# Reordering of Activation and Vector engine work around the first output projection, the start of the HGRN2 level loop and the memory pre-norm

A Trainium2 kernel in raw Bass, reviewed for correctness before it was run.

## The reference

~~~python
import math
import jax, jax.numpy as jnp
from jax import lax
import numpy as np
D_MODEL = 1024
BATCH = 1
SEQ = 256
DEPTH = 1
CHUNK = 64
RET_HEADS = 4
RET_HEAD_DIM = D_MODEL // 8
RET_WIDTH = RET_HEADS * RET_HEAD_DIM
POOL_WINDOWS = (2, 4, 8, 16)
POOL_GROUPS = len(POOL_WINDOWS)
POOL_GROUP_DIM = D_MODEL // 8
POOL_WIDTH = POOL_GROUPS * POOL_GROUP_DIM
MIX_WIDTH = RET_WIDTH + POOL_WIDTH
IN_WIDTH = 4 * RET_WIDTH + POOL_WIDTH
D_FF = ((8 * D_MODEL // 3 + 127) // 128) * 128
CONV_WIDTH = 3
ROPE_BASE = 10000.0
LN_EPS = 1e-5
RMS_EPS = 1e-6
DEEPNORM_ALPHA = (2.0 * DEPTH) ** 0.25
DEEPNORM_BETA = (8.0 * DEPTH) ** -0.25
def _layernorm(x, g, b):
    xf = x.astype(jnp.float32)
    mu = jnp.mean(xf, axis=-1, keepdims=True)
    var = jnp.mean(jnp.square(xf - mu), axis=-1, keepdims=True)
    y = (xf - mu) * lax.rsqrt(var + LN_EPS) * g.astype(jnp.float32) + b.astype(jnp.float32)
    return y.astype(x.dtype)
def _rope(t):
    s, dh = t.shape[1], t.shape[-1]
    inv_freq = ROPE_BASE ** (-jnp.arange(0, dh, 2, dtype=jnp.float32) / dh)
    ang = jnp.arange(s, dtype=jnp.float32)[:, None] * inv_freq[None, :]
    cos = jnp.cos(ang)[None, :, None, :]
    sin = jnp.sin(ang)[None, :, None, :]
    tf = t.astype(jnp.float32)
    t1, t2 = tf[..., : dh // 2], tf[..., dh // 2:]
    return jnp.concatenate([t1 * cos - t2 * sin, t1 * sin + t2 * cos], axis=-1)
def _retention(q, k, v):
    b, s, h, dh = q.shape
    nc = s // CHUNK
    log_gamma = jnp.log(1.0 - 2.0 ** (-5.0 - jnp.arange(h, dtype=jnp.float32)))
    idx = jnp.arange(CHUNK, dtype=jnp.float32)
    inner_decay = jnp.exp(log_gamma[:, None, None] * jnp.abs(idx[:, None] - idx[None, :]))
    q_decay = jnp.exp(log_gamma[None, :] * (idx[:, None] + 1.0))
    k_decay = jnp.exp(log_gamma[None, :] * (CHUNK - 1.0 - idx[:, None]))
    chunk_decay = jnp.exp(log_gamma * CHUNK)
    qc = q.reshape(b, nc, CHUNK, h, dh)
    kc = k.reshape(b, nc, CHUNK, h, dh)
    vc = v.reshape(b, nc, CHUNK, h, dh)
    scores = jnp.einsum('bnihd,bnjhd->bnhij', qc, kc) * inner_decay[None, None]
    inner = jnp.einsum('bnhij,bnjhe->bnihe', scores, vc)
    def step(state, inp):
        q_n, k_n, v_n = inp
        cross = jnp.einsum('bihd,bhde->bihe', q_n * q_decay[None, :, :, None], state)
        new_state = state * chunk_decay[None, :, None, None] + jnp.einsum(
            'bjhd,bjhe->bhde', k_n * k_decay[None, :, :, None], v_n)
        return new_state, cross
    state0 = jnp.zeros((b, h, dh, dh), jnp.float32)
    xs = (jnp.moveaxis(qc, 1, 0), jnp.moveaxis(kc, 1, 0), jnp.moveaxis(vc, 1, 0))
    _, cross = lax.scan(step, state0, xs)
    out = inner + jnp.moveaxis(cross, 0, 1)
    return out.reshape(b, s, h, dh)
def _pool_mixer(p, w_pool, pool_scale):
    b, s, _ = p.shape
    pf = p.astype(jnp.float32).reshape(b, s, POOL_GROUPS, POOL_GROUP_DIM)
    cs = jnp.cumsum(pf, axis=1)
    pos = jnp.arange(1, s + 1, dtype=jnp.float32)
    outs = []
    for gi, w in enumerate(POOL_WINDOWS):
        c = cs[:, :, gi]
        prev = jnp.pad(c, ((0, 0), (w, 0), (0, 0)))[:, :s]
        mean = (c - prev) / jnp.minimum(pos, float(w))[None, :, None]
        outs.append(mean - pf[:, :, gi])
    pooled = jnp.stack(outs, axis=2).astype(p.dtype)
    y = jnp.einsum('bsgc,gcd->bsgd', pooled, w_pool).reshape(b, s, POOL_WIDTH)
    return y * pool_scale
def _conv_ffn(x, w_up, conv_w, conv_b, w_down):
    s = x.shape[1]
    u = x @ w_up
    val, gate = u[..., :D_FF], u[..., D_FF:]
    gp = jnp.pad(gate, ((0, 0), (CONV_WIDTH - 1, 0), (0, 0)))
    h = conv_b + sum(gp[:, j:j + s] * conv_w[j] for j in range(CONV_WIDTH))
    return (jax.nn.silu(h) * val) @ w_down
def first_inputs(seed: int = 0) -> dict:
    key = jax.random.key(seed)
    ks = jax.random.split(key, 20)
    f32 = jnp.float32
    L = DEPTH
    x = jax.random.normal(ks[0], (BATCH, SEQ, D_MODEL), f32)
    sd = D_MODEL ** -0.5
    w_qk = jax.random.normal(ks[1], (L, D_MODEL, 2 * RET_WIDTH), f32) * sd
    w_v = jax.random.normal(ks[2], (L, D_MODEL, RET_WIDTH), f32) * sd * DEEPNORM_BETA
    w_g = jax.random.normal(ks[3], (L, D_MODEL, RET_WIDTH), f32) * sd
    w_p = jax.random.normal(ks[4], (L, D_MODEL, POOL_WIDTH), f32) * sd * DEEPNORM_BETA
    w_in = jnp.concatenate([w_qk, w_v, w_g, w_p], axis=-1)
    w_pool = jax.random.normal(ks[5], (L, POOL_GROUPS, POOL_GROUP_DIM, POOL_GROUP_DIM), f32) * POOL_GROUP_DIM ** -0.5
    pool_scale = 1.0 + 0.1 * jax.random.normal(ks[6], (L, POOL_WIDTH), f32)
    w_out = jax.random.normal(ks[7], (L, MIX_WIDTH, D_MODEL), f32) * MIX_WIDTH ** -0.5 * DEEPNORM_BETA
    ln1_g = 1.0 + 0.05 * jax.random.normal(ks[8], (L, D_MODEL), f32)
    ln1_b = 0.02 * jax.random.normal(ks[9], (L, D_MODEL), f32)
    w_up = jax.random.normal(ks[10], (L, D_MODEL, 2 * D_FF), f32) * sd * DEEPNORM_BETA
    conv_w = jax.random.normal(ks[11], (L, CONV_WIDTH, D_FF), f32) * CONV_WIDTH ** -0.5
    conv_b = 0.02 * jax.random.normal(ks[12], (L, D_FF), f32)
    w_down = jax.random.normal(ks[13], (L, D_FF, D_MODEL), f32) * D_FF ** -0.5 * DEEPNORM_BETA
    ln2_g = 1.0 + 0.05 * jax.random.normal(ks[14], (L, D_MODEL), f32)
    ln2_b = 0.02 * jax.random.normal(ks[15], (L, D_MODEL), f32)
    return {"x": x, "w_in": w_in, "w_pool": w_pool, "pool_scale": pool_scale, "w_out": w_out,
            "ln1_g": ln1_g, "ln1_b": ln1_b, "w_up": w_up, "conv_w": conv_w, "conv_b": conv_b,
            "w_down": w_down, "ln2_g": ln2_g, "ln2_b": ln2_b}
def first_block(x, w_in, w_pool, pool_scale, w_out, ln1_g, ln1_b, w_up, conv_w, conv_b,
              w_down, ln2_g, ln2_b):
    b, s, _ = x.shape
    for l in range(DEPTH):
        proj = x @ w_in[l]
        q, k, v, g, p = jnp.split(proj, [RET_WIDTH, 2 * RET_WIDTH, 3 * RET_WIDTH, 4 * RET_WIDTH], axis=-1)
        q = _rope(q.reshape(b, s, RET_HEADS, RET_HEAD_DIM))
        k = _rope(k.reshape(b, s, RET_HEADS, RET_HEAD_DIM)) * (RET_HEAD_DIM ** -0.5)
        v = v.reshape(b, s, RET_HEADS, RET_HEAD_DIM).astype(jnp.float32)
        ret = _retention(q, k, v)
        ret = ret * lax.rsqrt(jnp.mean(jnp.square(ret), axis=-1, keepdims=True) + RMS_EPS)
        ret = ret.reshape(b, s, RET_WIDTH).astype(x.dtype) * jax.nn.silu(g)
        pool = _pool_mixer(p, w_pool[l], pool_scale[l])
        mix = jnp.concatenate([ret, pool], axis=-1) @ w_out[l]
        x = _layernorm(DEEPNORM_ALPHA * x + mix, ln1_g[l], ln1_b[l])
        ffn = _conv_ffn(x, w_up[l], conv_w[l], conv_b[l], w_down[l])
        x = _layernorm(DEEPNORM_ALPHA * x + ffn, ln2_g[l], ln2_b[l])
    return x
Q_BLOCK = 128
HG_HEADS = 8
HG_DK = 128
HG_DV = D_MODEL // HG_HEADS
HG_KW = HG_HEADS * HG_DK
HG_VW = HG_HEADS * HG_DV
FOX_HEADS = 8
FOX_DH = 128
FOX_W = FOX_HEADS * FOX_DH
MEM_LEN = 256
MEM_HEADS = 4
MEM_DH = D_MODEL // MEM_HEADS
D_FF_2 = 2816
N_BRANCH = 2
EPS = 1e-6
IN_SPLITS = [HG_KW, HG_KW, HG_VW, HG_VW, FOX_W, FOX_W, FOX_W, FOX_HEADS, N_BRANCH * D_MODEL]
IN_COLS = sum(IN_SPLITS)
IN_OFFSETS = list(np.cumsum(IN_SPLITS)[:-1])
def rmsnorm(x, g):
    x32 = x.astype(jnp.float32)
    y = x32 * lax.rsqrt(jnp.mean(x32 * x32, axis=-1, keepdims=True) + EPS)
    return (y * g.astype(jnp.float32)).astype(x.dtype)
def swiglu(h, w_in, w_down):
    gate, up = jnp.split(h @ w_in, 2, axis=-1)
    return (jax.nn.silu(gate) * up) @ w_down
def hgrn2_chunkwise(q, f_logit, inp, lb):
    B, S = q.shape[0], q.shape[1]
    n = S // CHUNK
    f = lb + (1.0 - lb) * jax.nn.sigmoid(f_logit.astype(jnp.float32))
    logf = jnp.log(f)
    k = 1.0 - f
    q = jax.nn.silu(q.astype(jnp.float32))
    inp = inp.astype(jnp.float32)
    def to_chunks(t):
        return t.reshape(B, n, CHUNK, t.shape[2], t.shape[3]).transpose(1, 0, 3, 2, 4)
    qc, kc, ic = to_chunks(q), to_chunks(k), to_chunks(inp)
    bc = jnp.cumsum(to_chunks(logf), axis=3)
    mask = jnp.tril(jnp.ones((CHUNK, CHUNK), dtype=bool))[:, :, None]
    def step(state, xs):
        qt, kt, it, bt = xs
        diff = bt[:, :, :, None, :] - bt[:, :, None, :, :]
        decay = jnp.exp(jnp.where(mask, diff, -jnp.inf))
        a = jnp.einsum('bhtd,bhsd,bhtsd->bhts', qt, kt, decay)
        o_intra = jnp.einsum('bhts,bhsv->bhtv', a, it)
        o_inter = jnp.einsum('bhtd,bhdv->bhtv', qt * jnp.exp(bt), state)
        b_last = bt[:, :, -1:, :]
        new_state = jnp.exp(b_last[:, :, 0, :])[..., None] * state + jnp.einsum(
            'bhsd,bhsv->bhdv', kt * jnp.exp(b_last - bt), it)
        return new_state, o_intra + o_inter
    s0 = jnp.zeros((B, q.shape[2], HG_DK, HG_DV), jnp.float32)
    _, o = lax.scan(step, s0, (qc, kc, ic, bc))
    return o.transpose(1, 0, 3, 2, 4).reshape(B, S, HG_VW)
def fox_attention(q, k, v, f_logit):
    B, S, H, dh = q.shape
    n_blk = S // Q_BLOCK
    scale = 1.0 / math.sqrt(dh)
    c = jnp.cumsum(jax.nn.log_sigmoid(f_logit.astype(jnp.float32)), axis=1).transpose(0, 2, 1)
    k32 = k.astype(jnp.float32)
    v32 = v.astype(jnp.float32)
    qb = q.astype(jnp.float32).reshape(B, n_blk, Q_BLOCK, H, dh).transpose(1, 0, 3, 2, 4)
    cb = c.reshape(B, H, n_blk, Q_BLOCK).transpose(2, 0, 1, 3)
    kpos = jnp.arange(S)
    def block(args):
        qi, ci, blk = args
        s = jnp.einsum('bhqd,bkhd->bhqk', qi, k32) * scale
        s = s + ci[..., None] - c[:, :, None, :]
        qpos = blk * Q_BLOCK + jnp.arange(Q_BLOCK)
        s = jnp.where(kpos[None, :] <= qpos[:, None], s, -jnp.inf)
        p = jax.nn.softmax(s, axis=-1)
        return jnp.einsum('bhqk,bkhd->bqhd', p, v32)
    o = lax.map(block, (qb, cb, jnp.arange(n_blk)))
    return o.transpose(1, 0, 2, 3, 4).reshape(B, S, H * dh)
def mem_cross_attention(h, mem_n, w_mq, w_mkv, w_mo):
    B, S, _ = h.shape
    q = (h @ w_mq).reshape(B, S, MEM_HEADS, MEM_DH).astype(jnp.float32)
    k, v = jnp.split(mem_n @ w_mkv, 2, axis=-1)
    k = k.reshape(B, MEM_LEN, MEM_HEADS, MEM_DH).astype(jnp.float32)
    v = v.reshape(B, MEM_LEN, MEM_HEADS, MEM_DH).astype(jnp.float32)
    s = jnp.einsum('bqhd,bkhd->bhqk', q, k) * (1.0 / math.sqrt(MEM_DH))
    p = jax.nn.softmax(s, axis=-1)
    o = jnp.einsum('bhqk,bkhd->bqhd', p, v).reshape(B, S, D_MODEL).astype(h.dtype)
    return o @ w_mo
def second_inputs(seed: int = 0) -> dict:
    key = jax.random.key(seed)
    ks = iter(jax.random.split(key, 40))
    f32 = jnp.float32
    def w(shape, fan_in):
        return jax.random.normal(next(ks), shape, f32) * (fan_in ** -0.5)
    def gain(shape):
        return 1.0 + 0.05 * jax.random.normal(next(ks), shape, f32)
    L, D = DEPTH, D_MODEL
    return {
        "x": jax.random.normal(next(ks), (BATCH, SEQ, D), f32),
        "mem": jax.random.normal(next(ks), (BATCH, MEM_LEN, D), f32),
        "ffn1_pre_g": gain((L, D)),
        "ffn1_w_in": w((L, D, 2 * D_FF_2), D),
        "ffn1_w_down": w((L, D_FF_2, D), D_FF_2),
        "ffn1_post_g": gain((L, D)),
        "mix_pre_g": gain((L, D)),
        "w_in": w((L, D, IN_COLS), D),
        "hg_lb_logits": 0.5 * jax.random.normal(next(ks), (L + 1, HG_HEADS, HG_DK), f32),
        "hg_norm_g": gain((L, HG_VW)),
        "fox_f_bias": 1.0 + 0.5 * jax.random.normal(next(ks), (L, FOX_HEADS), f32),
        "w_branch_a": w((L, HG_VW, D), HG_VW),
        "w_branch_b": w((L, FOX_W, D), FOX_W),
        "b_gate": 0.02 * jax.random.normal(next(ks), (L, N_BRANCH * D), f32),
        "w_out": w((L, D, D), D),
        "mix_post_g": gain((L, D)),
        "mem_pre_g": gain((L, D)),
        "mem_kv_g": gain((L, D)),
        "w_mq": w((L, D, D), D),
        "w_mkv": w((L, D, 2 * D), D),
        "w_mo": w((L, D, D), D),
        "mem_post_g": gain((L, D)),
        "ffn2_pre_g": gain((L, D)),
        "ffn2_w_in": w((L, D, 2 * D_FF_2), D),
        "ffn2_w_down": w((L, D_FF_2, D), D_FF_2),
        "ffn2_post_g": gain((L, D)),
    }
def second_block(x, mem, ffn1_pre_g, ffn1_w_in, ffn1_w_down, ffn1_post_g,
              mix_pre_g, w_in, hg_lb_logits, hg_norm_g, fox_f_bias,
              w_branch_a, w_branch_b, b_gate, w_out, mix_post_g,
              mem_pre_g, mem_kv_g, w_mq, w_mkv, w_mo, mem_post_g,
              ffn2_pre_g, ffn2_w_in, ffn2_w_down, ffn2_post_g):
    B, S, D = x.shape
    lb_all = jnp.cumsum(jax.nn.softmax(hg_lb_logits.astype(jnp.float32), axis=0), axis=0)
    for l in range(DEPTH):
        h = rmsnorm(x, ffn1_pre_g[l])
        x = x + 0.5 * rmsnorm(swiglu(h, ffn1_w_in[l], ffn1_w_down[l]), ffn1_post_g[l])
        h = rmsnorm(x, mix_pre_g[l])
        q_a, f_a, i_a, g_a, q_b, k_b, v_b, f_b, gates = jnp.split(h @ w_in[l], IN_OFFSETS, axis=-1)
        o_a = hgrn2_chunkwise(q_a.reshape(B, S, HG_HEADS, HG_DK),
                              f_a.reshape(B, S, HG_HEADS, HG_DK),
                              i_a.reshape(B, S, HG_HEADS, HG_DV), lb_all[l])
        o_a = rmsnorm(o_a.astype(x.dtype), hg_norm_g[l]) * jax.nn.silu(g_a)
        y_a = o_a @ w_branch_a[l]
        o_b = fox_attention(q_b.reshape(B, S, FOX_HEADS, FOX_DH),
                            k_b.reshape(B, S, FOX_HEADS, FOX_DH),
                            v_b.reshape(B, S, FOX_HEADS, FOX_DH),
                            f_b + fox_f_bias[l])
        y_b = o_b.astype(x.dtype) @ w_branch_b[l]
        gate = jax.nn.sigmoid((gates + b_gate[l]).astype(jnp.float32)).reshape(B, S, N_BRANCH, D)
        y = (gate[:, :, 0] * y_a.astype(jnp.float32) + gate[:, :, 1] * y_b.astype(jnp.float32)).astype(x.dtype)
        x = x + rmsnorm(y @ w_out[l], mix_post_g[l])
        h = rmsnorm(x, mem_pre_g[l])
        mem_n = rmsnorm(mem, mem_kv_g[l])
        x = x + rmsnorm(mem_cross_attention(h, mem_n, w_mq[l], w_mkv[l], w_mo[l]), mem_post_g[l])
        h = rmsnorm(x, ffn2_pre_g[l])
        x = x + 0.5 * rmsnorm(swiglu(h, ffn2_w_in[l], ffn2_w_down[l]), ffn2_post_g[l])
    return x
def setup_inputs(seed=0):
    out = dict(first_inputs(seed))
    for name, value in second_inputs(seed + 1).items():
        if name != "x":
            out[name + "_2"] = value
    return out
def reference(
    x, w_in, w_pool, pool_scale, w_out, ln1_g, ln1_b, w_up, conv_w, conv_b, w_down, ln2_g,
    ln2_b, mem_2, ffn1_pre_g_2, ffn1_w_in_2, ffn1_w_down_2, ffn1_post_g_2, mix_pre_g_2, w_in_2,
    hg_lb_logits_2, hg_norm_g_2, fox_f_bias_2, w_branch_a_2, w_branch_b_2, b_gate_2, w_out_2,
    mix_post_g_2, mem_pre_g_2, mem_kv_g_2, w_mq_2, w_mkv_2, w_mo_2, mem_post_g_2, ffn2_pre_g_2,
    ffn2_w_in_2, ffn2_w_down_2, ffn2_post_g_2,
):
    x = first_block(
        x, w_in, w_pool, pool_scale, w_out, ln1_g, ln1_b, w_up, conv_w, conv_b, w_down, ln2_g,
        ln2_b,
    )
    return second_block(
        x, mem_2, ffn1_pre_g_2, ffn1_w_in_2, ffn1_w_down_2, ffn1_post_g_2, mix_pre_g_2, w_in_2,
        hg_lb_logits_2, hg_norm_g_2, fox_f_bias_2, w_branch_a_2, w_branch_b_2, b_gate_2,
        w_out_2, mix_post_g_2, mem_pre_g_2, mem_kv_g_2, w_mq_2, w_mkv_2, w_mo_2, mem_post_g_2,
        ffn2_pre_g_2, ffn2_w_in_2, ffn2_w_down_2, ffn2_post_g_2,
    )
_drawn_inputs = setup_inputs
def setup_inputs(seed=0):
    import zlib
    import numpy as np
    out = dict(_drawn_inputs(seed))
    spreads = {}
    factors = {'conv_b': 8.0, 'b_gate_2': 8.0, 'ffn2_pre_g_2': 3.106, 'ffn2_post_g_2': 4.236}
    for name, (base, spread) in spreads.items():
        noise = np.random.default_rng([zlib.crc32(name.encode()), seed]).standard_normal(out[name].shape)
        drawn = base * np.exp(spread * noise) if base else spread * noise
        out[name] = __import__('jax').numpy.asarray(drawn.astype(out[name].dtype))
    for name, factor in factors.items():
        out[name] = (out[name] * factor).astype(out[name].dtype)
    return out
~~~

## The kernel before

This version passed the check below.

Parts that the change does not touch are left out, as marked.

~~~python
from contextlib import ExitStack
import numpy as np
import concourse.bass as bass
from concourse import mybir
ALU = mybir.AluOpType
ACT = mybir.ActivationFunctionType
F32 = mybir.dt.float32
F32R = mybir.dt.float32r
BF16 = mybir.dt.bfloat16
U8 = mybir.dt.uint8
AX_X = mybir.AxisListType.X
P = 128
S = 256
TT = S // P
D = 1024
KC = D // P
NB = 512
RH = 4
FF = 2816
FC = FF // P
FB = FF // 256
CHUNK = 64
HH = 8
HALF = HH // 2
MH = 4
ALPHA = 2.0 ** 0.25
LN_EPS, RMS_EPS = 1e-5, 1e-6
SLOTS = 6
LEAD = 3
WARM = (7, 4)
GSLOTS = 3
LEVELS = (1, 2, 4, 8, 16, 32, 64)
NEG = -1e30
GAINS = ("ln1_g", "ln1_b", "ln2_g", "ln2_b", "ffn1_post", "mix_pre", "hg_norm", "gate0",
         "gate1", "mem_kv", "mix_post", "mem_pre", "mem_post", "ffn2_post")
NORMS = ("ret0", "ret1", "ret2", "ret3", "ln1", "ln2", "ffn1_pre", "ffn1_post", "mix_pre", "hg",
         "mem_kv", "mix_post", "mem_pre", "mem_post", "ffn2_pre", "ffn2_post")
BLOCKS = (("win1", 5), ("wout1", 2), ("up1", FB), ("down1", 0), ("upA", FB), ("downA", 0),
# ... lines 39 to 44 left out
FLOGIT = 7168
HG_STEPS = tuple((hf, lv) for hf in range(2) for lv in (0, *LEVELS, 128))
HG_SLOT = {u: [] for u in range(36)}
# ... lines 48 to 50 left out
FOX_SLOT = {u: [] for u in range(36)}
for _n in range(HH + 2):
    FOX_SLOT[26 + _n].append(_n)
OA_SLOT = {30 + _g: _g for _g in range(4)}
# ... lines 55 to 61 left out
PAIR_START = {"mq": 1, "mvb": 1}
# ... lines 63 to 70 left out
MEM_ORDER = (("mqT", 0), ("mqT", 1), ("ms", 0), ("ms", 1), ("mp", 0), ("mp", 1), ("mqT", 2), ("mqT", 3),
             ("mo", 0), ("mo", 1), ("ms", 2), ("ms", 3), ("mp", 2), ("mp", 3), ("mo", 2), ("mo", 3))
def aux_plan():
# ... lines 74 to 132 left out
    for g in range(4):
        use(("mkT", g))
    splits("mpre")
    for key in MEM_ORDER:
        use(key)
# ... lines 138 to 141 left out
HALVES = {"wout1": (1, 0), "mo": (0, 1)}
HALF_ORDER = {"wout1": ((1, 1), (0, 1), (0, 0), (1, 0)), "mo": ((0, 0), (1, 0), (0, 1), (1, 1))}
UNIT = unit_starts()
PAIR = pair_plan()
AUX = aux_plan()
NS = {name: TT * n for n, name in enumerate(NORMS)}
NS["mix_half"] = NS["ret0"]
def build(nc, dram, out_dram):
    ctx = ExitStack()
    with ctx:
        nc_sem = {}
        def sem(name):
            if name not in nc_sem:
                nc_sem[name] = ctx.enter_context(nc.semaphore(name))
# ... lines 156 to 164 left out
        KB = 1024
# ... lines 166 to 270 left out
        ps = ctx.enter_context(nc.psum_tensor("ps", [P, 8, NB], F32))
# ... lines 272 to 290 left out
        ROOT_ORDER = (("ret", 0),) + tuple((name, tt) for names in (
# ... lines 292 to 330 left out
        PRODUCT_OF = {"ffn1_post": "downA", "mem_post": "mo", "ffn2_post": "downB"}
        TILE_SIGNALS = (("wout1", 2), ("down1", 3), ("downA", 3), ("wout2", 1), ("mo", 2), ("downB", 3))
# ... lines 333 to 343 left out
        def _(sync):
# ... lines 345 to 374 left out
            for name, k in BLOCKS:
                w = dram[{"win1": "w_in", "wout1": "w_out", "up1": "w_up", "down1": "w_down",
                          "upA": "ffn1_w_in_2", "downA": "ffn1_w_down_2", "win2": "w_in_2",
                          "brA": "w_branch_a_2", "brB": "w_branch_b_2", "wout2": "w_out_2",
# ... lines 379 to 454 left out
        def _(pe):
# ... lines 456 to 467 left out
            def chunk_products(name, j, half, tt, th=xt_high, tr=xt_rest):
                n, _ = PAIR[name, j]
                if name == "wout1" and half == 0:
                    return [(pool_high[:, k, tt * P:(tt + 1) * P], pool_rest[:, k, tt * P:(tt + 1) * P], k * NB,
                             pair_of[n][:, tt, :], k == 0, False) for k in range(4)]
# ... lines 473 to 503 left out
            def first_units(name, key, src, ready):
                def before(tt, n):
# ... lines 506 to 510 left out
                    if n < 2:
                        wait_taken((key, 2 * tt + n))
                    elif tt == 0:
                        tile_transposes(key, src, ready, 1, (0,))
                by_tiles(UNIT[name], lambda tt: [(n, chunk_products(name, n // 2, n % 2, tt), unit_used if tt else None)
                                                 for n in range(LEAD)], before)
            def alternate(name, j, n, between=None):
                wait_pair(name, j)
# ... lines 519 to 530 left out
            def down(name, i, then=None):
                if i == 0:
# ... lines 533 to 542 left out
                    mm.then_inc(unit_used, 1)
                elif i < FB - LEAD:
                    unit(UNIT[name] + i, [down_products(kc, tt, n) for kc in (2 * i, 2 * i + 1) for tt in range(TT) for n in range(2)])
                elif i == FB - 1:
                    start = FB - LEAD
                    def passes(tt):
                        for n in range(2):
                            for k in range(LEAD):
                                last = k == LEAD - 1
                                signal = unit_used if tt and n else tile_done if last else None
                                yield k, [down_products(kc, tt, n) for kc in (2 * (start + k), 2 * (start + k) + 1)], signal
                    def before(tt, k):
                        if then and tt == 1 and k == 2 * LEAD - 1:
                            then()
                    by_tiles(UNIT[name] + start, passes, before)
# ... lines 558 to 568 left out
            def transposes(key, sources, then=None):
# ... lines 570 to 572 left out
                mm.then_inc(aux_done, 1)
            def token_groups(name, src, wait, kq=2):
                for g in range(TT * kq):
                    tt, q = divmod(g, kq)
# ... lines 577 to 660 left out
            pe.wait_ge(sem("pool_rest"), 2)
            alternate("wout1", 1, 0)
            for tt in range(TT):
                pe.wait_ge(sem("ret_ready"), tt + 1)
                transposes(("mixr", tt), [rout[:, tt, c * P:(c + 1) * P] for c in range(4)])
            wait_pair("wout1", 0)
            def x1_ready(tt, q):
                pe.wait_ge(x_ready, x_at("ln1", tt, q))
            def before(tt, k):
                if k == 1:
                    wait_taken(("mixr", tt))
                if tt == 1 and k == 2:
                    tile_transposes("x1", from_x, x1_ready, 0, (0,))
            by_tiles(UNIT["wout1"] + 1, lambda tt: [(k, chunk_products("wout1", (0, 0, 1)[k], int(k > 0), tt),
                                                     unit_used if tt else tile_done if k else None) for k in range(3)], before)
            def f1_ready(tt, q):
# ... lines 677 to 681 left out
            def conv_transposes(j):
                pe.wait_ge(pair_taken[j % 2], taken("up1", j)[1])
                for key, off in ((("convg", j), 256), (("convv", j), 0)):
                    transposes(key, [gv[:, j % 2, tt, off + c * P:off + (c + 1) * P]
                                     for c in range(2) for tt in range(TT)])
            first_units("up1", "x1", from_x, x1_ready)
            half_block("up1", 1, 1)
            conv_transposes(0)
            for j in range(2, FB):
                full_block("up1", j)
                conv_transposes(j - 1)
            for i in range(FB):
# ... lines 694 to 792 left out
            for u in range(36):
                j, half = divmod(u, 2)
                if u == 0:
                    first_units("win2", "m2", from_y, m2_ready)
                if u == LEAD:
                    fox_logits(0)
                last_levels = [n for n in HG_SLOT[u] if HG_STEPS[n][1] == 128]
                if u >= LEAD:
                    half_block("win2", j, half, between=(lambda: levels(last_levels[0])) if last_levels else None)
                if u == LEAD:
                    fox_logits(1)
                if u == 7:
# ... lines 805 to 834 left out
            wait_taken(("fo", HH - 1), ("fo", HH - 2))
            token_groups("ob", lambda tt, c: fo[:, c, tt, :], lambda tt, q: None)
            full_block("brA", 1, at_high, at_rest)
            wait_taken(*(("ob", g) for g in range(4)))
            full_block("brB", 0)
            token_groups("memn", lambda tt, c: mem[:, tt, c * P:(c + 1) * P],
                         lambda tt, q: pe.wait_ge(sem("mem_normed"), tt + 1))
            full_block("brB", 1)
            wait_taken(*(("memn", g) for g in range(4)))
            full_block("mk", 0, mt_high, mt_rest)
            token_groups("y2", from_y, lambda tt, q: pe.wait_ge(sem("y2_ready"), 2))
            full_block("mk", 1, mt_high, mt_rest)
            wait_taken(*(("y2", g) for g in range(4)))
# ... lines 848 to 855 left out
            half_block("mva", 0, 0, mt_high, mt_rest)
            tile_transposes("mpre", from_y, mpre_ready, 0)
            half_block("mva", 0, 1, mt_high, mt_rest, lambda: tile_transposes("mpre", from_y, mpre_ready, 1))
            def mem_query_transposes(j):
                n, count = taken("mq", j)
# ... lines 861 to 887 left out
            def last_heads():
                pe.wait_ge(pair_taken[PAIR["mvb", 0][0]], taken("mvb", 0)[1])
                mem_outputs(2)
                mem_outputs(3)
            wait_taken(*(("mpre", g) for g in range(4)))
            full_block("mq", 0)
            half_block("mq", 1, 0, between=lambda: mem_query_transposes(0))
# ... lines 895 to 917 left out
        def _(act):
# ... lines 919 to 954 left out
            def tile_groups(name, tt, dst=xt_high):
                for q in range(2):
                    group_to_high((name, 2 * tt + q), dst[:, 4 * q:4 * q + 4, tt * P:(tt + 1) * P])
            def token_groups(name, dst=xt_high):
                for tt in range(TT):
                    tile_groups(name, tt, dst)
# ... lines 961 to 1028 left out
                act.wait_ge(lead_landed[k], 16)
                act.activation(high[:, 0, c], raw[:, 0, c], ACT.Copy).then_inc(sem("lead_high") if k < 3 else unit_high, 1)
            split[0] = 1
            tile_groups("x", 1)
            for j, dst in enumerate((stage[:, 0, :, :], stage[:, 1, :, :], rp[:, :, :])):
                split_to(UNIT["win1"] + 2 * j + 4)
                take_block("win1", j, dst)
            for g in range(2):
                take(("rTq", g), rqT[:, 2 * g:2 * g + 2, :])
            split_to(UNIT["win1"] + 9)
            for g in range(2):
                take(("rTk", g), rkT[:, 2 * g:2 * g + 2, :])
            for g in range(2):
                take(("poolT", g), pooled[:, 2 * g:2 * g + 2, :])
            split_to(UNIT["win1"] + 10)
            take_block("win1", 3, rv[:, :, :])
            split_to(UNIT["wout1"] + 3)
            for g in range(2):
                out = aux(("pooly", g))
                for c in range(2):
                    ins = act.activation(pooly[:, 2 * g + c, :], out[:, c * S:(c + 1) * S], ACT.Copy,
                                         scale=small["pscale"][:, 2 * g + c:2 * g + c + 1])
                    if c == 0:
                        step(ins)
                ins.then_inc(aux_taken[AUX["pooly", g][1]], 1)
                settle()
                act.wait_ge(aux_taken[AUX["pooly", g][1]], AUX["pooly", g][2] + 1)
                act.activation(pool_high[:, 2 * g:2 * g + 2, :], pooly[:, 2 * g:2 * g + 2, :], ACT.Copy)\
                    .then_inc(sem("pool_high"), 1)
            for tt in range(TT):
                act.activation(rsq[:, tt, :], aux(("rout", tt)), ACT.Square, scale=P ** -0.5).then_inc(sem("ret_squares"), 1)
            act.wait_ge(sem("ret_sums"), TT)
            roots_of(sums[:, 0:TT * RH], "ret", 0, TT * RH, eps[:, 1:2])
            take_block("win1", 4, rg[:, :, :], ACT.Silu)
            split_to(UNIT["wout1"] + 4)
            for tt in range(TT):
                group_to_high(("mixr", tt), xt_high[:, 0:4, tt * P:(tt + 1) * P])
            split_to(UNIT["up1"] + LEAD)
            root_table()
            layer_root("ln1", 0)
            tile_groups("x1", 0)
            layer_root("ln1", 1)
            tile_groups("x1", 1)
            def conv_values(j):
                out = aux(("convg", j))
                if j >= 2:
                    act.wait_ge(sem("ffn_rest"), j - 1)
                for c in range(2):
                    f = 2 * j + c
                    act.activation(conv[:, j % 2, c, :], out[:, c * S:(c + 1) * S], ACT.Identity,
                                   scale=small["convw"][:, 3 * f + 2:3 * f + 3],
                                   bias=small["convb"][:, f:f + 1]).then_inc(sem("conv_last"), 1)
                act.wait_ge(aux_taken[6], AUX["convg", j][2] + 1)
                act.activation(convs[:, :, :], conv[:, j % 2, :, :], ACT.Silu).then_inc(sem("conv_silu"), 1)
                act.wait_ge(aux_taken[7], AUX["convv", j][2] + 1)
                act.activation(ht_high[:, 2 * j:2 * j + 2, :], conv[:, j % 2, :, :], ACT.Copy)\
                    .then_inc(sem("ffn_high"), 1)
            act.wait_ge(consts1_landed, 16 * CONSTS1)
            def up1_block(j):
                split_to(UNIT["up1"] + 2 * j + 5)
                take_block("up1", j, gv[:, j % 2, :, :])
                if j:
                    conv_values(j - 1)
            for j in range(FB):
                up1_block(j)
            split_to(UNIT["down1"] + 5)
            conv_values(FB - 1)
            split_to(UNIT["upA"] + LEAD)
            root_table()
            layer_root("ln2", 0)
# ... lines 1099 to 1131 left out
            square_half(0, 0, "ffn1_post")
            split_to(UNIT["win2"] + LEAD)
            post_norm("ffn1_post", 0)
            group_to_high(("m2", 0), xt_high[:, 0:4, 0:P])
# ... lines 1136 to 1172 left out
            for u in range(36):
# ... lines 1174 to 1196 left out
                if half:
                    if what == "f":
                        scaled("win2", j, stage[:, j % 2, :, :], ACT.Sigmoid)
                    elif what == "q":
                        if u != 5:
                            scaled("win2", j, stage[:, j % 2, :, :], ACT.Tanh, "mix_half", sem("q_tanh"))
                    elif what == "g":
                        act.wait_ge(sem("level_exp"), len(HG_STEPS) - 2)
                        scaled("win2", j, hg[:, :, c], ACT.Tanh, "mix_half", sem("g_tanh"))
                    elif what in ("fq", "fk"):
                        scaled("win2", j, stage[:, j % 2, :, :])
                    elif what == "i":
                        scaled("win2", j, hi_[:, :, c])
                    elif what == "fv":
                        scaled("win2", j, fv[:, :, c])
                    else:
# ... lines 1213 to 1216 left out
                for n in HG_SLOT[u]:
                    if n == 0:
                        level_exp(1)
                    elif n + 1 < len(HG_STEPS):
                        level_exp(n + 1)
                    if n == len(HG_STEPS) - 1:
# ... lines 1223 to 1244 left out
            split_to(UNIT["brA"] + 4)
            token_groups("ob")
            split_to(UNIT["brB"] + 2)
            act.wait_ge(mem_landed, 16)
            for tt in range(TT):
                square_tile("mem_kv", tt, mem[:, tt, :], y[:, tt, :])
            split_to(UNIT["brB"] + 4)
            token_groups("memn", mt_high)
            split_to(UNIT["mk"] + 4)
            take_block("mk", 0, kstage[:, :, 0:NB])
            token_groups("y2")
            split_to(UNIT["wout2"] + 2)
            take_block("mk", 1, kstage[:, :, NB:D])
# ... lines 1258 to 1271 left out
            split_to(UNIT["mq"] + 2)
            token_groups("mpre")
            late_pre_norm("mem_pre", "mix_post")
            split_to(UNIT["mq"] + 4)
# ... lines 1276 to 1318 left out
            square_half(0, 0, "mem_post")
            split_to(UNIT["upB"] + LEAD)
            post_norm("mem_post", 0)
            group_to_high(("f2", 0), xt_high[:, 0:4, 0:P])
# ... lines 1323 to 1334 left out
        def _(vec):
# ... lines 1336 to 1374 left out
            def tile_groups(name, tt, th=xt_high, tr=xt_rest, halves_=(0, 1)):
                for q in halves_:
                    at = (slice(None), slice(4 * q, 4 * q + 4), slice(tt * P, (tt + 1) * P))
                    group_to_rest((name, 2 * tt + q), th[at], tr[at])
            def token_groups(name, th=xt_high, tr=xt_rest):
                for tt in range(TT):
                    tile_groups(name, tt, th, tr)
# ... lines 1382 to 1470 left out
                c = slice(k * NB, (k + 1) * NB)
                vec.wait_ge(*((sem("lead_high"), k + 1) if k < 3 else (unit_high, 1)))
                vec.tensor_tensor(rest[:, 0, c], raw[:, 0, c], high[:, 0, c].bitcast(F32), ALU.subtract)\
                    .then_inc(sem("lead_rest") if k < 3 else unit_rest, 1)
            split[0] = 1
            tile_groups("x", 1)
            split_to(UNIT["win1"] + 10)
            vec.wait_ge(consts1_landed, 16 * CONSTS1)
            for h in range(RH):
                src = aux(("rscore", h))
                took(("rscore", h), vec.tensor_tensor(rsc[:, h, :], src[:, 0:384], decay[:, h, :], ALU.mult))
            split_to(UNIT["wout1"] + 3)
            for g in range(2):
                vec.wait_ge(sem("pool_high"), g + 1)
                k = slice(2 * g, 2 * g + 2)
                vec.tensor_tensor(pool_rest[:, k, :], pooly[:, k, :], pool_high[:, k, :].bitcast(F32), ALU.subtract)\
                    .then_inc(sem("pool_rest"), 1)
            for tt in range(TT):
                vec.wait_ge(sem("ret_squares"), tt + 1)
                vec.tensor_reduce(sums[:, RH * tt:RH * tt + RH], rsq[:, tt, :].rearrange("p (h d) -> p h d", h=RH),
                                  AX_X, ALU.add).then_inc(sem("ret_sums"), 1)
            recip_roots("ret", 0, TT * RH)
            for tt in range(TT):
                r4 = recips[:, RH * tt:RH * tt + RH].unsqueeze(2).to_broadcast([P, RH, P])
                o = rout[:, tt, :]
                took(("rout", tt), vec.tensor_tensor(o.rearrange("p (h d) -> p h d", h=RH),
                                                     aux(("rout", tt)).rearrange("p (h d) -> p h d", h=RH), r4, ALU.mult))
                vec.wait_ge(aux_taken[AUX["rout", tt][1]], AUX["rout", tt][2] + 1)
                vec.wait_ge(pair_taken[0], taken("win1", 4)[1])
                vec.tensor_tensor(o, o, rg[:, tt, :], ALU.mult).then_inc(sem("ret_ready"), 1)
            split_to(UNIT["wout1"] + 4)
            for tt in range(TT):
                at = (slice(None), slice(0, 4), slice(tt * P, (tt + 1) * P))
                group_to_rest(("mixr", tt), xt_high[at], xt_rest[at])
            split_to(UNIT["up1"] + 2)
            half_stats("wout1", 0, 0)
            split_to(UNIT["up1"] + LEAD)
            half_stats("wout1", 0, 1)
            layer_norm("ln1", 0)
            tile_groups("x1", 0, halves_=(0,))
            half_stats("wout1", 1, 0)
            tile_groups("x1", 0, halves_=(1,))
            half_stats("wout1", 1, 1)
            layer_norm("ln1", 1)
            tile_groups("x1", 1)
            def conv_values(j):
                src = aux(("convg", j)).rearrange("p (c s) -> p c s", c=2)
                val = ps[:, 7, :].rearrange("p (c s) -> p c s", c=2)
                vec.wait_ge(sem("conv_last"), 2 * j + 2)
                for tap, back in ((1, 1), (0, 2)):
                    for c in range(2):
                        d = conv[:, j % 2, c, back:S]
                        ins = vec.scalar_tensor_tensor(d, src[:, c, 0:S - back], small["convw"][:, 3 * (2 * j + c) + tap:3 * (2 * j + c) + tap + 1],
                                                       d, ALU.mult, ALU.add)
                        if (tap, c) == (0, 1):
                            took(("convg", j), ins)
                        else:
                            step(ins)
                    if tap == 1:
                        settle()
                vec.wait_ge(sem("conv_silu"), j + 1)
                aux(("convv", j))
                took(("convv", j), vec.tensor_tensor(conv[:, j % 2, :, :], convs[:, :, :], val, ALU.mult))
                vec.wait_ge(sem("ffn_high"), j + 1)
                k = slice(2 * j, 2 * j + 2)
                vec.tensor_tensor(ht_rest[:, k, :], conv[:, j % 2, :, :], ht_high[:, k, :].bitcast(F32),
                                  ALU.subtract).then_inc(sem("ffn_rest"), 1)
            def up1_block(j):
                split_to(UNIT["up1"] + 2 * j + 5)
                if j:
                    conv_values(j - 1)
# ... lines 1542 to 1546 left out
            half_stats("down1", 0, 0)
            split_to(UNIT["upA"] + LEAD)
            half_stats("down1", 0, 1)
            layer_norm("ln2", 0)
# ... lines 1551 to 1607 left out
            half_scaled("ffn1_post", 0.5, 0, 0)
            split_to(UNIT["win2"] + LEAD)
            post_norm("ffn1_post", 0.5, 0, "mix_pre")
            tile_groups("m2", 0, halves_=(0,))
# ... lines 1612 to 1627 left out
            def diff(n):
# ... lines 1629 to 1645 left out
                ins.then_inc(sem("level_diff"), 1)
            def apply_decays(n):
                hf, lv = HG_STEPS[n]
                hs = slice(HALF * hf, HALF * hf + HALF)
# ... lines 1650 to 1667 left out
                    src = view(aux(("lv", hf, lv, 0)).rearrange("p (h t) -> p h t", h=HALF))
                    took(("lv", hf, lv, 0), vec.copy_predicated(d, view(m.unsqueeze(1).to_broadcast([P, HALF, P])), src))
                    vec.wait_ge(aux_taken[AUX["lv", hf, lv, 0][1]], AUX["lv", hf, lv, 0][2] + 1)
                    return
                for g in range(2):
                    src = aux(("lv", hf, 0, g)).rearrange("p (h t s) -> p h t s", h=2, t=TT)
                    for c in range(2):
                        d = ha[:, 2 * g + c, 0:S].rearrange("p (t s) -> p t s", t=TT)
                        ins = vec.copy_predicated(d, m.unsqueeze(1).to_broadcast([P, TT, P]), src[:, c])
                        if c == 0:
                            step(ins)
                    took(("lv", hf, 0, g), ins)
                settle()
            def fox_log_sigmoids():
                step(vec.memset(fones[:, :], 1.0))
                z = aux(("flog", 0))[:, 0:2 * TT * HH].rearrange("p (t n h) -> p t n h", t=TT, n=2)
                for tt in range(TT):
                    step(vec.scalar_tensor_tensor(flog[:, tt, :], z[:, tt, 0, :], factor[tt], small["flb"][:, :], ALU.mult, ALU.add))
                settle()
                for tt in range(TT):
                    ins = vec.scalar_tensor_tensor(flog[:, tt, :], z[:, tt, 1, :], factor[tt], flog[:, tt, :], ALU.mult, ALU.add)
                    if tt == 0:
                        step(ins)
                took(("flog", 0), ins)
                vec.wait_ge(aux_taken[AUX["flog", 0][1]], AUX["flog", 0][2] + 1)
                step(vec.tensor_scalar(flmin[:, :, :], flog[:, :, :], 0.0, None, ALU.min))
                settle()
            for u in range(36):
                for n in HG_SLOT[u]:
                    hf, lv = HG_STEPS[n]
                    if lv == 0:
                        for g in range(2):
                            key = ("qT", 2 * hf + g)
                            vec.wait_ge(aux_taken[AUX[key][1]], AUX[key][2] + 1)
                    else:
                        apply_decays(n)
                    if n + 1 < len(HG_STEPS) and HG_STEPS[n + 1][1]:
                        diff(n + 1)
                if u == 5:
                    vec.wait_ge(sem("flog_ln"), 1)
                    vec.tensor_tensor(flog[:, :, :], flabs[:, :, :], flmin[:, :, :], ALU.subtract).then_inc(sem("flog_ready"), 1)
                if u == 7:
                    src = ps[0:HH, AUX["flog", 1][1], 0:S]
                    aux(("flog", 1))
                    took(("flog", 1), vec.tensor_tensor_scan(fcum[:, :], fones[:, :], src, 0.0, ALU.mult, ALU.add))
                    vec.wait_ge(aux_taken[AUX["flog", 1][1]], AUX["flog", 1][2] + 1)
                    step(vec.memset(fcum_high[:, :].bitcast(F32), 0.0))
                    step(vec.memset(fcum_rest[:, :].bitcast(F32), 0.0))
                    settle()
                    vec.sem_inc(sem("fcum_ready"), 1)
                split_to(UNIT["win2"] + u + 5)
                j, half = divmod(u, 2)
                what = WIN2[j][0]
                c = slice((j % 2) * NB, (j % 2 + 1) * NB)
                if u == 5:
                    vec.wait_ge(sem("q_tanh"), 1)
                    take_silu(j, stage[:, j % 2, :, :])
                if half and j and WIN2[j - 1][0] == "f":
                    k = (j - 1) % 2
                    if k:
                        vec.wait_ge(sem("f_log"), k)
                    for g in range(2):
                        src = aux(("fT", 2 * k + g))
                        for c in range(2):
                            h = HALF * k + 2 * g + c
                            ins = vec.tensor_scalar(he[:, 2 * g + c, :], src[:, c * S:(c + 1) * S], lb[:, 1, h:h + 1],
                                                    lb[:, 0, h:h + 1], ALU.mult, ALU.add)
                            if c == 0:
                                step(ins)
                        took(("fT", 2 * k + g), ins)
                    settle()
                    for g in range(2):
                        vec.wait_ge(aux_taken[AUX["fT", 2 * k + g][1]], AUX["fT", 2 * k + g][2] + 1)
                    vec.tensor_scalar(hk[:, HALF * k:HALF * k + HALF, :], he[:, :, :], -1.0, 1.0, ALU.mult, ALU.add)\
                        .then_inc(sem("f_ready"), 1)
                    vec.wait_ge(sem("f_log"), k + 1)
                    for h in range(HALF * k, HALF * k + HALF):
                        step(vec.tensor_tensor_scan(hb[:, h, :], scanstart[:, :], hb[:, h, :], 0.0, ALU.mult, ALU.add))
                    settle()
                for n in HG_SLOT[u]:
                    hf, lv = HG_STEPS[n]
                    if lv == 0:
                        vec.wait_ge(sem("level_ready"), n + 1)
                    place_scores(n)
                    if lv == 128:
                        for tt in range(TT):
                            took(("hgo", hf, tt), vec.tensor_copy(ho[:, hf, tt, :], aux(("hgo", hf, tt))))
                        if hf == 0:
                            vec.memset(ha[:, :, :], 0.0).then_inc(sem("level_ready"), 1)
                if half:
                    if what == "q" and u != 5:
                        vec.wait_ge(sem("q_tanh"), j % 2 + 1)
                        take_silu(j, stage[:, j % 2, :, :])
                    elif what == "g":
                        vec.wait_ge(sem("g_tanh"), j % 2 + 1)
                        take_silu(j, hg[:, :, c])
                    elif what == "gate":
                        g = (j - 14) // 2
                        bias, values = gain(f"gate{g}")[:, c], block_values("win2", j)
                        for tt in range(TT):
                            ins = vec.scalar_tensor_tensor(gate[g][:, tt, c], values[:, tt, :], factor[tt], bias, ALU.mult, ALU.add)
                            if tt == 0:
                                step(ins)
                        took_block("win2", j, ins)
                if u == 3:
                    fox_log_sigmoids()
                if u == 5:
                    vec.memset(ha[:, :, :], 0.0).then_inc(sem("level_ready"), 1)
                if u == 8:
                    vec.wait_ge(sem("fcum_high"), 1)
                    vec.tensor_tensor(fcum_rest[0:HH, :], fcum[:, :], fcum_high[0:HH, :].bitcast(F32), ALU.subtract)\
                        .then_inc(sem("fcum_rest"), 1)
                if u in (26, 28):
                    tt = (u - 26) // 2
                    n = NS["hg"] + tt
                    recip_roots("hg", tt)
                    step(vec.tensor_scalar(recips[:, n:n + 1], recips[:, n:n + 1], 0.5, None, ALU.mult))
                    settle()
# ... lines 1786 to 1807 left out
                        attention_out(("fs", n - 2), ("fo", n - 2), fo[:, n - 2, :, :], P, n - 2)
            for g in range(2):
                vec.wait_ge(sem("gate_tanh"), 2 * g + 2)
                step(vec.tensor_scalar(gate[g][:, :, :], gate[g][:, :, :], 0.5, 0.5, ALU.mult, ALU.add))
            settle()
            split_to(UNIT["brA"] + 4)
            for j in range(2):
                if j:
                    token_groups("ob")
                    split_to(UNIT["brB"] + 2)
                d = gate[0][:, :, j * NB:(j + 1) * NB]
                took_block("brA", j, vec.tensor_tensor(d, d, block_values("brA", j), ALU.mult))
            for tt in range(TT):
                r, g = recip_roots("mem_kv", tt), gain("mem_kv")
                vec.scalar_tensor_tensor(mem[:, tt, :], mem[:, tt, :], r, g, ALU.mult, ALU.mult)\
                    .then_inc(sem("mem_normed"), 1)
            split_to(UNIT["brB"] + 4)
            for j in range(2):
                c = slice(j * NB, (j + 1) * NB)
                d = gate[1][:, :, c]
                took_block("brB", j, vec.tensor_tensor(d, d, block_values("brB", j), ALU.mult))
                vec.wait_ge(pair_taken[j], taken("brB", j)[1])
                vec.tensor_tensor(y[:, :, c], gate[0][:, :, c], d, ALU.add).then_inc(sem("y2_ready"), 1)
                if j == 0:
                    token_groups("memn", mt_high, mt_rest)
                    split_to(UNIT["mk"] + 2)
            split_to(UNIT["mk"] + 4)
            token_groups("y2")
            split_to(UNIT["wout2"] + 4)
            took_block("wout2", 0, vec.tensor_copy(y[:, :, 0:NB], block_values("wout2", 0)))
            split_to(UNIT["mva"] + 2)
            mix_post_norm(0)
            split_to(UNIT["mq"] + 1)
            mix_post_norm(1)
            split_to(UNIT["mq"] + 2)
            token_groups("mpre")
            for tt in range(TT):
                recip_roots("mem_pre", tt)
            c = NS["mem_pre"]
            vec.tensor_scalar(recips[:, c:c + TT], recips[:, c:c + TT], S ** -0.5, None, ALU.mult).then_inc(sem("scales_ready"), 1)
            scales[0] += 1
            split_to(UNIT["mq"] + 4)
            split_to(UNIT["mvb"] + 2)
            split_to(UNIT["mo"] + 1)
            def maxima(h):
                src = aux(("ms", h)).rearrange("p (t s) -> p t s", t=TT)
                vec.tensor_reduce(small["negmax"][:, h, :], src, AX_X, ALU.max, negate=True).then_inc(sem("mem_max"), 1)
            def normalise(h):
                _, bank, used = AUX["ms", h]
                vec.wait_ge(aux_taken[bank], used + 1)
                sums_ = small["expsum"][:, h, :]
                step(vec.reciprocal(sums_, sums_))
                settle()
                p = mp[h % 2][:, :, :]
                vec.tensor_tensor(p, p, sums_.unsqueeze(2).to_broadcast([P, TT, S]), ALU.mult).then_inc(sem("mem_scaled"), 1)
            def head_rest(h):
                group_to_rest(("mo", h), xt_high[:, 2 * h:2 * h + 2, :], xt_rest[:, 2 * h:2 * h + 2, :])
            maxima(0)
            maxima(1)
            normalise(0)
            normalise(1)
            split_to(UNIT["mo"] + 2)
            head_rest(0)
            head_rest(1)
            split_to(UNIT["mo"] + 3)
            maxima(2)
            maxima(3)
            normalise(2)
            normalise(3)
            split_to(UNIT["mo"] + 4)
# ... lines 1878 to 1881 left out
            half_scaled("mem_post", 1.0, 0, 0)
            split_to(UNIT["upB"] + LEAD)
            post_norm("mem_post", 1.0, 0)
            tile_groups("f2", 0, halves_=(0,))
# ... lines 1886 to 1894 left out
def constants():
# ... lines 1896 to 1904 left out
    for n in LEVELS:
        pairs = (s // (2 * n) == t // (2 * n)) & (s % (2 * n) < n)
        levels.append(np.tile(pairs[:, t[0] % (2 * n) >= n], (1, TT)))
# ... lines 1908 to 1927 left out
_VECTORS = {"ln1_g": "ln1_g", "ln1_b": "ln1_b", "ln2_g": "ln2_g", "ln2_b": "ln2_b",
# ... lines 1929 to 1932 left out
_WEIGHTS = ["w_in", "w_out", "w_up", "w_down", "ffn1_w_in_2", "ffn1_w_down_2", "w_in_2", "w_branch_a_2",
            "w_branch_b_2", "w_out_2", "w_mq_2", "w_mkv_2", "w_mo_2", "ffn2_w_in_2", "ffn2_w_down_2", "w_pool"]
def kernel(**inputs):
# ... lines 1936 to 1953 left out
    for name, a in laid.items():
        a = np.ascontiguousarray(a)
        arrays[f"in_{name}_dram"] = a
        dram[name] = nc.dram_tensor(f"in_{name}_dram", a.shape, mybir.dt.from_np(a.dtype), kind="ExternalInput").ap()
    out = nc.dram_tensor("out_0_dram", (S, D), F32, kind="ExternalOutput").ap()
# ... lines 1959 to 1962 left out
~~~

## The change

The change moves work between waits so that neither engine idles. The Activation engine converts one more `up1` weight unit before it takes the `mixr` transposes, and the Vector engine finishes its `up1` lead units before it collects the `wout1` statistics. The first level's decay products are formed in the slot of step 0, so the tensor engine finds the level-1 operands ready sooner. The Vector engine also serves the `mpre` groups before it splits the second `mq` unit.

~~~diff
--- before.py
+++ after.py
@@ -1059,9 +1059,9 @@
                 act.activation(rsq[:, tt, :], aux(("rout", tt)), ACT.Square, scale=P ** -0.5).then_inc(sem("ret_squares"), 1)
             act.wait_ge(sem("ret_sums"), TT)
             roots_of(sums[:, 0:TT * RH], "ret", 0, TT * RH, eps[:, 1:2])
             take_block("win1", 4, rg[:, :, :], ACT.Silu)
-            split_to(UNIT["wout1"] + 4)
+            split_to(UNIT["up1"] + 1)
             for tt in range(TT):
                 group_to_high(("mixr", tt), xt_high[:, 0:4, tt * P:(tt + 1) * P])
             split_to(UNIT["up1"] + LEAD)
             root_table()
@@ -1501,11 +1501,10 @@
             split_to(UNIT["wout1"] + 4)
             for tt in range(TT):
                 at = (slice(None), slice(0, 4), slice(tt * P, (tt + 1) * P))
                 group_to_rest(("mixr", tt), xt_high[at], xt_rest[at])
-            split_to(UNIT["up1"] + 2)
+            split_to(UNIT["up1"] + LEAD)
             half_stats("wout1", 0, 0)
-            split_to(UNIT["up1"] + LEAD)
             half_stats("wout1", 0, 1)
             layer_norm("ln1", 0)
             tile_groups("x1", 0, halves_=(0,))
             half_stats("wout1", 1, 0)
@@ -1698,9 +1697,9 @@
                     if lv == 0:
                         for g in range(2):
                             key = ("qT", 2 * hf + g)
                             vec.wait_ge(aux_taken[AUX[key][1]], AUX[key][2] + 1)
-                    else:
+                    elif n != 1:
                         apply_decays(n)
                     if n + 1 < len(HG_STEPS) and HG_STEPS[n + 1][1]:
                         diff(n + 1)
                 if u == 5:
@@ -1747,8 +1746,10 @@
                 for n in HG_SLOT[u]:
                     hf, lv = HG_STEPS[n]
                     if lv == 0:
                         vec.wait_ge(sem("level_ready"), n + 1)
+                    if n == 0:
+                        apply_decays(1)
                     place_scores(n)
                     if lv == 128:
                         for tt in range(TT):
                             took(("hgo", hf, tt), vec.tensor_copy(ho[:, hf, tt, :], aux(("hgo", hf, tt))))
@@ -1838,10 +1839,10 @@
             split_to(UNIT["mva"] + 2)
             mix_post_norm(0)
             split_to(UNIT["mq"] + 1)
             mix_post_norm(1)
+            token_groups("mpre")
             split_to(UNIT["mq"] + 2)
-            token_groups("mpre")
             for tt in range(TT):
                 recip_roots("mem_pre", tt)
             c = NS["mem_pre"]
             vec.tensor_scalar(recips[:, c:c + TT], recips[:, c:c + TT], S ** -0.5, None, ALU.mult).then_inc(sem("scales_ready"), 1)
~~~

## The check

The check is the build for the chip, then a run in the instruction-level simulator with its race detector on. The run must end, and the outputs must be finite and agree with the reference within bounds. The ways it can end:

A. it passes
B. a data race: two accesses to the same memory (SBUF, PSUM or DRAM) that nothing orders, a PSUM bank conflict among them
C. a semaphore race: a wait that different increments can meet, or an increment or clear that is not ordered with a wait and can change what the wait sees
D. deadlock or hang: instructions wait on each other for ever, whether the build finds the cycle, the simulator stops, or the run times out
E. NaN or inf turns up in an output or on the way
F. wrong values: finite, but they differ from the reference by more than the check allows
G. a read of memory that was never written or still holds another tile's data, or an access out of bounds
H. the build refuses the kernel: no space, an operand or instruction that the hardware rules do not allow, or a check of the builder such as low-precision accumulation
I. the chip stops the program with an error

## The review, before the run

The edit changes the order of instructions inside two in-order queues. No formula, shape or dtype changes, so the main hazards are a new wait cycle, or an ordering that was only implied by the old position.

**Activation, `split_to(UNIT["up1"] + 1)` before `mixr`.** The `wout1` entry has two blocks of two units, so `UNIT["up1"]` should be `UNIT["wout1"] + 4`. One extra unit, index wout1+4, is now split first.
- With `SLOTS = 6` its high slot last held wout1-2, which is win1+8. The preceding `take_block("win1", 4, ...)` already needs that product finished.
- Its raw slot needs the Vector remainder of win1+8, done under `split_to(UNIT["win1"] + 10)`.
- Vector reaches `split_to(UNIT["wout1"] + 4)` without any `mixr` result, so it can form its remainders while Activation is still splitting. No cycle.

**Vector, `split_to(UNIT["up1"] + LEAD)` before both `half_stats`.**
- The last unit is up1+2 = wout1+6, whose slot held wout1+0. The PE consumes that unit in `alternate("wout1", 1, 0)`, before the `mixr` transposes.
- The units held until tile 1 ends are wout1+1 to wout1+3, and none is needed here.
- Activation splits up1+2 before `layer_root("ln1", 0)`, so it does not wait on the delayed statistics.
- The old code already had this split ahead of `layer_norm("ln1", 0)`, on which the PE's `x1_ready` depends.

**`mpre` before the second `mq` unit.**
- Activation splits mq+1 before its own `token_groups("mpre")`. If `wout2` has four units and `mva` two, that slot held wout2+1, whose remainder predates this point.
- The PE issues both `mpre` tiles around the `mva` halves, whose remainders are covered by `split_to(UNIT["mva"] + 2)`.
- mq+1 is first read by `full_block("mq", 0)`, after `wait_taken(*(("mpre", g) for g in range(4)))`. Vector takes the groups, then splits mq+1, then the PE goes on.
- Writes to `xt_rest` follow the transposes, which follow the `wout2` matmuls in PE order.

**`apply_decays(1)` in step 0's slot.** This place deserves the least trust.
- *Counts.* The `ha` memset at u == 5 makes `level_ready` 1. Vector waits for `n + 1 = 1` before `apply_decays(1)`, which should make it 2. Step 8 should make it 9 and the second memset 10, matching the wait at n = 9. `elif n != 1` prevents a second application, and step 10 keeps its old place.
- *Inputs.* The first pass over n = 0 waits for both `qT` groups and issues `diff(1)`. `hk` and the scanned `hb` come from earlier slots. Activation runs `level_exp(1)` in its n = 0 slot.
- *Operand buffer.* Later levels come after `place_scores` of the level before, which proves the PE has finished reading. Step 1 loses that protection. Step 0 has no decay product of its own, so level 0 should read plain q and k, and nothing older should be in the operand buffer.
- *Exponent buffer.* `diff(2)` still follows `apply_decays(1)` in Vector order, provided steps 0 and 1 have separate slots.
- *Cycle.* `place_scores(0)` now waits indirectly for `level_exp(1)`. Activation reaches that after its takes for the same u. A hang would follow if one of those takes depended on a PE transpose that waits for a level-0 bank. Level 0 uses two aux results, and the visible q path needs only the PE's weight half and `q_tanh`. The hidden aux plan is a residue.
- *PE running ahead.* Level 1 may start sooner, but its score bank is guarded by `aux_taken`, and it does not read `ha`.

PSUM readers and writers keep their aux and pair semaphores. The race detector should see `diff(1)`, `level_exp(1)`, `apply_decays(1)` and level 1 chained through semaphores. Arithmetic order is unchanged, and no read comes before its initialisation.

Chances: A 0.81, B 0.05, C 0.01, D 0.08, E 0.01, F 0.02, G 0.01, H 0.01, I 0.00.

Forecast: A

## The result

The version failed with a data race.

~~~text
RaceCondition: Single-core race (core 0)
WRITE(ha_114) without proper synchronization with prior op WRITE(ha_114) which is DVE instruction #403, but this WRITE is only synchronized with DVE instructions through #402.
Prior Instruction I-8759 : DVE CopyPredicated out=[dt.float32@ha_114_set+1152:[[1536, 128], [1, 256]]] in=[dt.uint8@levelmask_60_set:[[1024, 128], [0, 2], [1, 128]], dt.float32@ps_set+3328:[[4096, 128], [1, 256]]]  update:S[aux_taken6]++1
Current Instruction I-8768 : DVE CopyPredicated wait:S[aux_done]>=78 out=[dt.float32@ha_114_set+1:[[1536, 128], [384, 4], [2, 128]]] in=[dt.uint8@levelmask_60_set+128:[[1024, 128], [0, 4], [1, 128]], dt.float32@ps_set+2560:[[4096, 128], [1, 512]]]  update:S[aux_taken5]++1
~~~

## The repair

A later version passed the same check. Against the failing version:

~~~diff
--- before.py
+++ after.py
@@ -1671,18 +1671,20 @@
                 for g in range(2):
                     src = aux(("lv", hf, 0, g)).rearrange("p (h t s) -> p h t s", h=2, t=TT)
                     for c in range(2):
                         d = ha[:, 2 * g + c, 0:S].rearrange("p (t s) -> p t s", t=TT)
                         ins = vec.copy_predicated(d, m.unsqueeze(1).to_broadcast([P, TT, P]), src[:, c])
                         if c == 0:
                             step(ins)
                     took(("lv", hf, 0, g), ins)
                 settle()
+                for g in range(2):
+                    vec.wait_ge(aux_taken[AUX["lv", hf, 0, g][1]], AUX["lv", hf, 0, g][2] + 1)
             def fox_log_sigmoids():
                 step(vec.memset(fones[:, :], 1.0))
                 z = aux(("flog", 0))[:, 0:2 * TT * HH].rearrange("p (t n h) -> p t n h", t=TT, n=2)
                 for tt in range(TT):
                     step(vec.scalar_tensor_tensor(flog[:, tt, :], z[:, tt, 0, :], factor[tt], small["flb"][:, :], ALU.mult, ALU.add))
                 settle()
                 for tt in range(TT):
                     ins = vec.scalar_tensor_tensor(flog[:, tt, :], z[:, tt, 1, :], factor[tt], flog[:, tt, :], ALU.mult, ALU.add)
                     if tt == 0:
~~~

## Why

**The two writes.** Both instructions in the message belong to `place_scores`, and both write `ha`.
- The prior one starts at element 1152. A row of `ha` has 1536 elements and a head has 384, so 1152 = 3 × 384 is head 3: `2 * g + c` with g = 1, c = 1. Its source starts at 3328 = 6 × 512 + 256, the second half of bank 6. It is the last copy of level 0 and increments `aux_taken6`.
- The current one starts at element 1 and covers four heads, 128 elements each at step 2. It is level 1's copy from bank 5 (2560 = 5 × 512). Its head-3 part lies inside the prior range.

The edit treats step 1 differently only in the first half of the heads, so this is steps 0 and 1.

**The gap.** The level-0 branch signals its copies on two kinds of semaphore:
- `if c == 0:` / `step(ins)`
- `took(("lv", hf, 0, g), ins)` for c = 1.

It then ends with `settle()`. The body of `settle` is left out, but its use elsewhere shows that it covers `step` instructions. After some `took` calls the code waits on `aux_taken` explicitly, as in `fox_log_sigmoids` and in the other branch of `place_scores`. Four consecutive copies numbered #400 to #403 fit the message: `settle()` reaches #402 (g = 1, c = 0), and #403 (g = 1, c = 1) is awaited by nothing on the Vector engine before level 1's copy.

**Why the old order passed.** `apply_decays(1)` used to run between `place_scores(0)` and `place_scores(1)`. Counting `level_ready` suggests that each `apply_decays` increments it once: two memsets plus steps 1 to 8 make the 10 awaited at n = 9. The PE's level 1 needs those operands, and Vector waits for `aux_done` before `place_scores(1)`. On that reading the wait implied completion of a Vector instruction later than #403, and the checker's "through" appears to count everything before such an instruction. A settle inside `apply_decays` would have had the same effect; its body is left out, so which one it was is not shown.

The change adds `if n == 0:` / `apply_decays(1)` ahead of `place_scores(0)` and skips it later with `elif n != 1:`. By the message, the `aux_done>=78` wait no longer proves that #403 has completed. `diff(2)` still comes later, but nothing before `place_scores(1)` waits for it. Bank 5 being free says nothing about `aux_taken6`.

**The repair.** It adds a loop over g with `vec.wait_ge(aux_taken[AUX["lv", hf, 0, g][1]], AUX["lv", hf, 0, g][2] + 1)` after `settle()`. The g = 1 wait is met by #403 itself, so level 1 cannot be issued before that write has completed. This is a real order, not a silenced check, and it keeps the early `apply_decays(1)`. By the message's "through #402", the g = 0 copy was already covered, so the g = 0 wait should not be needed; the g = 1 wait alone is not run.

The second half gets the wait too. There `apply_decays(10)` still stands in between, so nothing shows that it was needed.

The repaired version keeps the moved `mixr`, `half_stats` and `mpre` lines and passes, so they show no fault of their own in this check.

**Not settled.** The `HG_SLOT` entries for the early steps and the bodies of `step`, `settle`, `took` and `apply_decays` are left out. That steps 0 and 1 sit in different slots is inferred from the old version passing.

## On a chip

Harm on a chip is not shown. The Trainium skill's page "VectorE: DVE Perf Modes" reports stale same-engine read-after-write without a semaphore, but no measurement of two overlapping writes, and other Vector work such as `diff(2)` lies between these two. The copies are also predicated: level 1's mask selects only even s with odd t, while level 0's mask is left out, so the elements really written may not even coincide.

## The review in hindsight

The review picked the right place, `apply_decays(1)` in step 0's slot, and had named the right class at the start: an ordering "only implied by the old position". It then followed the operands, the exponent buffer and the counts, but not the destination `ha`.

The place where the check stopped short is "Level 1 may start sooner, but its score bank is guarded by `aux_taken`, and it does not read `ha`." That is about the PE and a PSUM bank. Vector's own two `place_scores` calls both write `ha`, and their order was taken for granted.

The visible code points to it, though the helper bodies are left out. The level branch of `place_scores` ends with a wait on `aux_taken`; the level-0 branch ends with `settle()` only, although its last instruction is signalled by `took`. Asking what awaits that `took` before step 1 leads to the call that had just been moved away.

## What to carry to other kernels

When work moves to an earlier place in one engine's queue, list the pairs of instructions it used to stand between and check that each pair that shares memory is still ordered, on the Vector engine by a wait or an explicit drain that covers it. Two writes on the Vector engine count: this checker wants a wait or an explicit drain that orders them. Where a helper signals some instructions on one semaphore and some on another, check that the closing waits cover every one of them, the last included. An order that held only because later work was chained behind it can go away when that work moves.
